# A change to a kernel

A Trainium2 kernel in Tile. Each change is traced through the code before it is run; then its result is given, and at the end why.

## The inputs

From the reference program:

~~~python
D_MODEL = 1024
BATCH = 1
SEQ = 1024
DEPTH = 1
N_MIXERS = 3
RMS_EPS = 1e-6
BLOCK = 128
NEG = -1e30
SWA_HEAD_DIM = 64
SWA_HEADS = D_MODEL // SWA_HEAD_DIM
SWA_KV_HEADS = SWA_HEADS // 8
SWA_GROUP = SWA_HEADS // SWA_KV_HEADS
WINDOW = 128
SB_HEAD_DIM = 64
SB_HEADS = D_MODEL // SB_HEAD_DIM
RET_QK_DIM = 256
RET_HEADS = D_MODEL // RET_QK_DIM
RET_V_DIM = 2 * RET_QK_DIM
D_FF = 4 * D_MODEL
N_A = len(range(0, DEPTH, N_MIXERS))
N_B = len(range(1, DEPTH, N_MIXERS))
N_C = len(range(2, DEPTH, N_MIXERS))
kernel_name = "hybrid_swa_stickbreak_retnet_trunk"
_drawn_inputs = setup_inputs
def setup_inputs(seed: int = 0) -> dict:
    key = jax.random.key(seed)
    ks = jax.random.split(key, 16)
    def dense(k, shape):
        return jax.random.normal(k, shape, jnp.float32) * (shape[-2] ** -0.5)
    def gain(k, shape):
        return 1.0 + 0.02 * jax.random.normal(k, shape, jnp.float32)
    swa_qkv_dim = (SWA_HEADS + 2 * SWA_KV_HEADS) * SWA_HEAD_DIM
    ret_in_dim = 2 * RET_HEADS * RET_QK_DIM + 2 * RET_HEADS * RET_V_DIM
    return {
        "x": jax.random.normal(ks[0], (BATCH, SEQ, D_MODEL), jnp.float32),
        "attn_norm": gain(ks[1], (DEPTH, D_MODEL)),
        "mlp_norm": gain(ks[2], (DEPTH, D_MODEL)),
        "final_norm": gain(ks[3], (D_MODEL,)),
        "swa_w_qkv": dense(ks[4], (N_A, D_MODEL, swa_qkv_dim)),
        "swa_sinks": 0.5 * jax.random.normal(ks[5], (N_A, SWA_HEADS), jnp.float32),
        "swa_w_o": dense(ks[6], (N_A, SWA_HEADS * SWA_HEAD_DIM, D_MODEL)),
        "sb_w_qkv": dense(ks[7], (N_B, D_MODEL, 3 * SB_HEADS * SB_HEAD_DIM)),
        "sb_w_o": dense(ks[8], (N_B, SB_HEADS * SB_HEAD_DIM, D_MODEL)),
        "ret_w_in": dense(ks[9], (N_C, D_MODEL, ret_in_dim)),
        "ret_w_o": dense(ks[10], (N_C, RET_HEADS * RET_V_DIM, D_MODEL)),
        "mlp_w_up": dense(ks[11], (DEPTH, D_MODEL, D_FF)),
        "mlp_w_down": dense(ks[12], (DEPTH, D_FF, D_MODEL)),
    }
def setup_inputs(seed=0):
    import zlib
    import numpy as np
    out = dict(_drawn_inputs(seed))
    spreads = {}
    factors = {'attn_norm': 5.903, 'mlp_norm': 8.462, 'final_norm': 26.979, 'swa_sinks': 82.082}
    for name, (base, spread) in spreads.items():
        noise = np.random.default_rng([zlib.crc32(name.encode()), seed]).standard_normal(out[name].shape)
        drawn = base * np.exp(spread * noise) if base else spread * noise
        out[name] = __import__('jax').numpy.asarray(drawn.astype(out[name].dtype))
    for name, factor in factors.items():
        out[name] = (out[name] * factor).astype(out[name].dtype)
    return out
~~~

## The kernel

This version passes the check below. Parts that the changes do not touch are left out, as marked.

~~~python
import numpy as np
import concourse.bass as bass
import concourse.tile as tile
from concourse import mybir
F32 = mybir.dt.float32
F32R = mybir.dt.float32r
I32 = mybir.dt.int32
AF = mybir.ActivationFunctionType
ALU = mybir.AluOpType
AX = mybir.AxisListType
PSUM = bass.MemoryType.PSUM
P = 128
T = 1024
DM = 1024
KT = DM // P
H = 16
# ... lines 17 to 24 stand in the diff
RATE = 5.05
SCALE = HD ** -0.5
class Ordered:
    def __init__(self, tc, engine):
        self.tc, self.engine, self.ordered, self.prev = tc, engine, False, None
    def __getattr__(self, name):
        method = getattr(self.engine, name)
        def emit(*args, **kw):
            ins = method(*args, **kw)
            if self.ordered and self.prev is not None:
                self.tc.add_manual_dep(
                    ins.ins, self.prev,
                    mybir.DependencyInfo(mybir.DependencyClass.NoSync, mybir.DependencyReason.DATA), reason="order")
            self.prev = ins.ins.name if self.ordered else None
            return ins
        return emit
class Item:
    def __init__(self, first, second):
        self.steps = [first, second] if first else [second]
    def run(self):
        while self.steps:
            self.steps.pop(0)()
def trunk(tc, xT, gains, wqkv, wo, wup, wdn, bias_d, sinks_d, ident_d, mask_d, outT):
    nc = tc.nc
    v, s, g, pe = (Ordered(tc, e) for e in (nc.vector, nc.scalar, nc.gpsimd, nc.tensor))
    const = tc.alloc_tile_pool(name="const", bufs=1)
    big = tc.alloc_tile_pool(name="big", bufs=1)
    pmm = tc.alloc_tile_pool(name="pmm", bufs=2, space=PSUM)
    def atile(dt, name):
        return big.tile([P, 1024], dt, tag="A", name=name, bufs=16)
    def qtile(dt, name):
        return big.tile([P, 1024], dt, tag="Q", name=name, bufs=8)
    def otile(dt, name):
        return big.tile([P, 1024], dt, tag="O", name=name, bufs=6)
    def wtile(dt, name):
        return big.tile([P, 1024], dt, tag="W", name=name, bufs=6)
    def rtile(name):
        return big.tile([P, 1024], F32, tag="R", name=name, bufs=3)
    def mmtile(name):
        return pmm.tile([P, 512], F32, tag="mm", name=name)
    ident = const.tile([P, P], F32, name="ident")
    ones = const.tile([P, P], F32, name="ones")
    mask = const.tile([P, P], I32, name="mask")
    gn = const.tile([P, 3, KT], F32, name="gn")
    sinks = const.tile([P, KT, 4], F32, name="sinks")
    rq = const.tile([P, NB], F32, name="rq")
    eps = const.tile([P, 1], F32, name="eps")
    v.memset(ones, 1.0)
    v.memset(eps, EPS)
    def mm(out, lhsT, rhs, start, stop, **kw):
        pe.matmul(out, lhsT=lhsT, rhs=rhs, start=start, stop=stop, **kw)
    def tr(out, in_):
        pe.transpose(out, in_, ident)
    def wsplit(raw, hi, lo, sl):
        s.copy(hi[:, sl], raw[:, sl])
        v.tensor_tensor(lo[:, sl], raw[:, sl], hi[:, sl].bitcast(F32), op=ALU.subtract)
    def wload(src, alloc, name):
        raw = rtile(f"{name}_r")
        nc.sync.dma_start(raw, src)
        hi = alloc(F32R, f"{name}_h")
        lo = alloc(F32R, f"{name}_l")
        wsplit(raw, hi, lo, slice(0, 1024))
        return hi, lo
    def mm3(ps, w, x, sl, first, last):
        wh, wl = w
        xh, xl = x
        mm(ps, wh, xh[:, sl], first, False)
        mm(ps, wh, xl[:, sl], False, False)
        mm(ps, wl, xh[:, sl], False, last)
    def wsl(w, i):
        return w[0][:, i * P:(i + 1) * P], w[1][:, i * P:(i + 1) * P]
    def colsum(ps, sq, n, first, last):
        for b in range(n):
            mm(ps[:, b:b + 1], sq[:, b * P:(b + 1) * P], ones[:, 0:1], first and b == 0, last and b == n - 1,
               skip_group_check=True)
    def rstd(ps, n, name):
        st = const.tile([P, 4, NB], F32, tag="st", name=f"{name}_st", bufs=3)
        var, y0, b_, y = (st[:, i, 0:n] for i in range(4))
        s.activation(y, ps[:, 0:n], AF.Sqrt, bias=eps, scale=1.0 / DM)
        v.tensor_scalar(var, ps[:, 0:n], 1.0 / DM, EPS, op0=ALU.mult, op1=ALU.add)
        v.reciprocal(y0, y)
        v.tensor_tensor(b_, y0, y0, op=ALU.mult)
        v.scalar_tensor_tensor(b_, b_, -0.5, var, op0=ALU.mult, op1=ALU.mult)
        v.scalar_tensor_tensor(y, b_, 1.5, y0, op0=ALU.add, op1=ALU.mult)
        return y
    def diag(rn, b0, n, dg):
        v.tensor_tensor(dg[:, 0:n * P].rearrange("p (b c) -> p b c", b=n), ident.unsqueeze(1).to_broadcast([P, n, P]),
                        rn[:, b0:b0 + n].unsqueeze(2).to_broadcast([P, n, P]), op=ALU.mult)
    def bcast(n, ps, dg):
        mm(ps[:, 0:n * P], ones, dg[:, 0:n * P], True, True)
    att = tc.alloc_tile_pool(name="att", bufs=1)
    patt = tc.alloc_tile_pool(name="patt", bufs=1, space=PSUM)
    pe.ordered = True
    s.activation(rq, ones[:, 0:NB], AF.Square)
    warm = patt.tile([P, 512], F32, tag="pt", name="warm")
    for i in range(WARM):
        mm(warm[:, 0:P], ones, ones, True, True)
# ... lines 122 to 124 left out
    psk = patt.tile([P, 4, 256], F32, tag="S", name="psk", bufs=2)
    psv = patt.tile([P, 4, 256], F32, tag="S", name="psv", bufs=2)
    psk = psk.rearrange("p a b -> p (a b)")
    psv = psv.rearrange("p a b -> p (a b)")
    ssq, rbc = otile(F32, "ssq"), otile(F32, "rbc")
    HALVES = (slice(0, 512), slice(512, 1024))
    wkv = [(rtile(f"{n}_r"), wtile(F32R, f"{n}_h"), wtile(F32R, f"{n}_l")) for n in ("wk", "wv")]
    def kvpart(i, sl):
        raw, hi, lo = wkv[i]
        nc.sync.dma_start(raw[:, sl], wqkv[8 + i][:, sl])
        wsplit(raw, hi, lo, sl)
    xr = [qtile(F32, f"xr{k}") for k in range(KT)]
    sqs = {0: ssq}
    def squares(k):
        if k:
            sqs[k] = big.tile([P, 1024], F32, tag="PP", name=f"sq{k}", bufs=4)
        s.activation(sqs[k], xr[k], AF.Square)
        if 0 < k < 5:
            g.tensor_tensor(ssq, ssq, sqs[k], op=ALU.add)
        if k > 5:
            v.tensor_tensor(sqs[5], sqs[5], sqs[k], op=ALU.add)
        if k == KT - 1:
            v.tensor_tensor(ssq, ssq, sqs[5], op=ALU.add)
    n1_ps = small("pt", "n1_ps")
    rn = None
    for k in range(KT):
        xh = atile(F32R, f"xh{k}")
        xl = atile(F32R, f"xl{k}")
        for sl in HALVES if k == 0 else (slice(0, 1024),):
            nc.sync.dma_start(xr[k][:, sl], xT[:, k, sl])
            if k == 0 and sl.start == 0:
                nc.sync.dma_start(gn, gains)
                kvpart(0, slice(0, 256))
            s.activation(xh[:, sl], xr[k][:, sl], AF.Copy, scale=gn[:, 0, k:k + 1])
            v.scalar_tensor_tensor(xl[:, sl], xr[k][:, sl], gn[:, 0, k:k + 1], xh[:, sl].bitcast(F32),
                                   op0=ALU.mult, op1=ALU.subtract)
        for ka, sl in ((1, slice(256, 512)), (2, slice(512, 1024))):
            if k == ka:
                kvpart(0, sl)
                kvpart(1, sl)
        if k == 0:
            kvpart(1, slice(0, 256))
# ... lines 167 to 172 left out
        xg.append((xh, xl))
        if k == KT - 1:
            squares(k - 1)
            squares(k)
        for ps, w in ((psk, wkv[0]), (psv, wkv[1])):
            for sl in HALVES:
                mm3(ps[:, sl], wsl(w[1:], k), xg[k], sl, k == 0, k == KT - 1)
            if k == KT - 1 and rn is None:
                colsum(n1_ps, ssq, NB, True, True)
                rn = rstd(n1_ps, NB, "n1")
    qst, o_t, live, wts = {}, {}, {}, {}
# ... lines 184 to 186 left out
    jobs = [("q", m) for m in range(KT)] + [("o", mp) for mp in range(4)]
    def item(queue, first, second):
        it = Item(first, second)
        queue.append(it)
        return it
    def misc(n, any_=True):
        while later:
            it = later.pop(0)
            if it.steps:
                it.steps.pop(0)()
        while n and (evq or (any_ and prq)):
            it = (evq or prq).pop(0)
            if it.steps:
                it.steps.pop(0)()
                later.append(it)
# ... lines 202 to 205 left out
    def prepare(j):
# ... lines 207 to 209 left out
        raw = rtile(f"w{j}_r")
        nc.sync.dma_start(raw, wqkv[m] if kind == "q" else wo[0, m])
        hi, lo = wtile(F32R, f"w{j}_h"), wtile(F32R, f"w{j}_l")
        wts[j] = (hi, lo, [item(
            prq, lambda sl=sl: s.copy(hi[:, sl], raw[:, sl]),
            lambda sl=sl: v.tensor_tensor(lo[:, sl], raw[:, sl], hi[:, sl].bitcast(F32), op=ALU.subtract))
            for sl in HALVES])
    halves_out = []
    def fill_steps():
        for j, (kind, m) in enumerate(jobs):
            if kind == "q":
# ... lines 221 to 223 left out
                a, b = qtile(F32R, f"qa{m}"), qtile(F32R, f"qb{m}")
                qst[m] = (a, b, [])
            else:
                prepare(j + 1)
                if m == 0:
                    for i in range(KT):
                        hm = atile(F32, f"h{i}")
                        nc.sync.dma_start(hm, xT[:, i])
                        h.append(hm)
            hi, lo, its = wts[j]
            flush(its)
            groups = [(m, hf, KT) for hf in range(2)] if kind == "q" else [
                (2 * m + mi, hf, 4) for mi in range(2) for hf in range(2)]
            for mo, hf, nk in groups:
                if len(halves_out) > 1:
                    flush(halves_out.pop(0))
                ps = mmtile(f"f{j}_{mo}_{hf}")
                sl = HALVES[hf]
                for k in range(nk):
                    if kind == "q":
                        w, x = wsl((hi, lo), k), xg[k]
                    else:
                        w, x = wsl((hi, lo), (mo % 2) * 4 + k), o_t[k]
                    mm3(ps, w, x, sl, k == 0, k == nk - 1)
                    if k < nk - 1:
                        yield
                if kind == "q":
                    def hi_part(ps=ps, sl=sl, a=a, b=b):
                        s.copy(a[0:64, sl], ps[0:64])
                        s.copy(b[64:128, sl], ps[64:128])
                    def lo_part(ps=ps, sl=sl, a=a, b=b):
                        v.tensor_tensor(a[64:128, sl], ps[0:64], a[0:64, sl].bitcast(F32), op=ALU.subtract)
                        v.tensor_tensor(b[0:64, sl], ps[64:128], b[64:128, sl].bitcast(F32), op=ALU.subtract)
                    its = [item(evq, hi_part, lo_part)]
                    qst[m][2].append(its)
                else:
                    its = [item(evq, None, lambda ps=ps, sl=sl, mo=mo: v.tensor_tensor(
                        h[mo][:, sl], ps, h[mo][:, sl], op=ALU.add))]
                halves_out.append(its)
                yield
    filler = fill_steps()
    def fill(n):
        for _ in range(n):
            if next(filler, 0) == 0:
                return False
        return True
    def u_sinks(u):
        pr, b = divmod(u, 4)
        if b == 0:
            bias = att.tile([P, 2, P], F32, tag="bias", name=f"bias{pr}", bufs=2)
            nc.sync.dma_start(bias, bias_d[pr])
            live["bias", pr] = bias
        t = att.tile([P, 4, P + 1], F32, tag="t", name=f"t{u}", bufs=4)
        sm = att.tile([P, 3, 4], F32, tag="sm", name=f"sm{u}", bufs=4)
# ... lines 278 to 281 left out
    def u_scores(u):
        pr, b = divmod(u, 4)
        kg = pr // 4
        S = patt.tile([P, 4, 256], F32, tag="S", name=f"S{u}", bufs=2)
# ... lines 286 to 288 left out
        for bl in range(2):
            n = 2 * b + bl
            k0 = max(n - 1, 0) * P
            for hd in range(2):
                q = qst[pr][hd][:, n * P:(n + 1) * P]
                i = 2 * bl + hd
                mm(S[:, i], q, KH[kg][:, k0:k0 + 256], True, False)
                mm(S[:, i], q, KL[kg][:, k0:k0 + 256], False, True)
    def u_take(u):
        b = u % 4
        S, tm = live["S", u], live["t", u][:, :, 0:P]
        if b:
            s.copy(tm, S[:, :, 0:P])
            v.copy_predicated(tm, mask_b, S[:, :, P:2 * P])
        else:
            s.copy(tm[:, 2:4], S[:, 2:4, 0:P])
            v.copy_predicated(tm[:, 0:2], mask_b[:, 0:2], S[:, 0:2, 0:P])
            v.copy_predicated(tm[:, 2:4], mask_b[:, 2:4], S[:, 2:4, P:2 * P])
    def u_bias(u):
        pr, b = divmod(u, 4)
        tm = live["t", u][:, :, 0:P]
        for bl in range(2):
            n = 2 * b + bl
            v.scalar_tensor_tensor(tm[:, 2 * bl:2 * bl + 2], tm[:, 2 * bl:2 * bl + 2], rq[:, n:n + 1],
                                   live["bias", pr], op0=ALU.mult, op1=ALU.add)
    def u_max(u):
        v.tensor_reduce(live["sm", u][:, 0], live["t", u], axis=AX.X, op=ALU.max, negate=True)
# ... lines 316 to 319 left out
    def u_norm(u):
        tm, sm = live["t", u][:, :, 0:P], live["sm", u]
        v.reciprocal(sm[:, 2], sm[:, 1])
        g.tensor_tensor(tm, tm, sm[:, 2].unsqueeze(2).to_broadcast([P, 4, P]), op=ALU.mult)
# ... lines 324 to 329 left out
    def u_split(u):
        pt = live["pt", u]
        hl = att.tile([P, 2, 512], F32R, tag="hl", name=f"hl{u}", bufs=2)
        live["hl", u] = hl
        s.copy(hl[:, 0], pt)
        v.tensor_tensor(hl[:, 1], pt, hl[:, 0].bitcast(F32), op=ALU.subtract)
    def u_masks(u):
        hl = live["hl", u]
        cp = []
        for nm_, co, op_ in (("cur", 1, ALU.is_ge), ("prv", -1, ALU.is_gt)):
            m_ = big.tile([P, 1024], F32R, tag="PP", name=f"{nm_}{u}", bufs=4).rearrange("p (a c) -> p a c", a=2)
            g.affine_select(out=m_.rearrange("p a (h q) -> p (a h) q", h=4),
                            in_=hl.bitcast(F32).rearrange("p a (h q) -> p (a h) q", h=4),
                            pattern=[[0, 8], [co, P]], compare_op=op_, fill=0.0,
                            base=0, channel_multiplier=-co)
            cp.append(m_)
        live["cp", u] = cp
    def u_values(u):
# ... lines 348 to 358 left out
        for i, (bl, n, m_, x) in enumerate(terms):
            mm(pv[:, bl].rearrange("p h q -> p (h q)"), VV[n][:, kg].rearrange("p a d -> p (a d)"),
               m_[:, x, bl * 256:bl * 256 + 256], i == 0, i == len(terms) - 1, skip_group_check=True)
    def u_low(u):
        pv = live["pv", u]
        c = att.tile([P, 256], F32, tag="c", name=f"c{u}", bufs=2).rearrange("p (a q) -> p a q", a=2)
        live["c", u] = c
        s.copy(c[0:64], pv[64:128, :, 0])
        s.copy(c[64:128], pv[0:64, :, 1])
    def u_sum(u):
        pv, c = live["pv", u], live["c", u]
        for hd in range(2):
            rows = slice(hd * 64, hd * 64 + 64)
            v.tensor_tensor(c[rows], pv[rows, :, hd], c[rows], op=ALU.add)
    def u_high(u):
        pr, b = divmod(u, 4)
        if b == 0:
            alloc = otile if pr < 3 else ktile if pr == 3 else wtile if pr == 4 else atile
            o_t[pr] = (alloc(F32R, f"oh{pr}"), alloc(F32R, f"ol{pr}"))
        s.copy(o_t[pr][0][:, b * 256:b * 256 + 256], live["c", u].rearrange("p a q -> p (a q)"))
    def u_rest(u):
        pr, b = divmod(u, 4)
        hi, lo = (x[:, b * 256:b * 256 + 256] for x in o_t[pr])
        v.tensor_tensor(lo, live["c", u].rearrange("p a q -> p (a q)"), hi.bitcast(F32), op=ALU.subtract)
    def ktile(dt, name):
        return big.tile([P, 1024], dt, tag="K", name=name, bufs=4)
# ... lines 385 to 387 left out
    dg1 = [otile(F32, f"dg1_{hf}") for hf in range(2)]
    for hf in range(2):
        diag(rn, hf * 4, 4, dg1[hf])
    v.tensor_scalar(rq, rn, SCALE, None, op0=ALU.mult)
    kf, vT = otile(F32, "kf"), otile(F32, "vT")
    s.copy(vT, psv)
    fill(Q0)
    for hf in range(2):
        ps = small(("pv", "pt")[hf], f"n1_{hf}")
        bcast(4, ps, dg1[hf])
        s.copy(rbc[:, HALVES[hf]], ps)
        v.tensor_tensor(kf[:, HALVES[hf]], psk[:, HALVES[hf]], rbc[:, HALVES[hf]], op=ALU.mult)
    def kprep(kg, queue):
        kh = big.tile([P, 1024], F32R, tag="K", name=f"kh{kg}", bufs=4)
        kl = big.tile([P, 1024], F32R, tag="K", name=f"kl{kg}", bufs=4)
        src = slice(kg * 64, kg * 64 + 64)
        oth = slice(64 - kg * 64, 128 - kg * 64)
        def one(sl):
            s.copy(kh[src, sl], kf[src, sl])
            s.copy(kh[oth, sl], kh[src, sl].bitcast(F32))
        def two(sl):
            v.tensor_tensor(kl[src, sl], kf[src, sl], kh[src, sl].bitcast(F32), op=ALU.subtract)
            v.tensor_copy(kl[oth, sl], kl[src, sl].bitcast(F32))
        KH.append(kh)
        KL.append(kl)
        return [item(queue, lambda sl=sl: one(sl), lambda sl=sl: two(sl)) for sl in HALVES]
    def vprep(n):
        ps = small(("pt", "pv")[n % 2], f"vt{n}")
        tr(ps[:, 0:P], vT[:, n * P:(n + 1) * P])
        vv = att.tile([P, 2, 2, 64], F32R, name=f"vv{n}")
        pv_ = ps[:, 0:P].rearrange("p (g d) -> p g d", g=2)
        s.activation(vv[:, :, 0], pv_, AF.Copy, scale=rn[:, n:n + 1])
        v.scalar_tensor_tensor(vv[:, :, 1], pv_, rn[:, n:n + 1], vv[:, :, 0].bitcast(F32),
                               op0=ALU.mult, op1=ALU.subtract)
        VV.append(vv)
    flush(kprep(0, []))
    fill(8 - Q0)
    for n in range(NB):
        fill(1)
        misc(1)
        vprep(n)
    NU = 4 * KT
    for u in range(3):
        u_sinks(u)
    kprep(1, prq)
    for e in (v, s, g):
        e.ordered = True
    due = 0.0
    for i in range(-2, NU + 2):
        n3 = [0, 0, 0]
        for x in range(3):
            due += RATE / 3
            n3[x] = int(due)
            due -= n3[x]
        on = lambda u: 0 <= u < NU
        if on(i + 2):
            u_scores(i + 2)
        if on(i - 2):
            u_sum(i - 2)
        if on(i + 1):
            u_exp(i + 1, (0, 1))
        misc(1, False)
        fill(n3[0])
        if on(i + 2):
            u_take(i + 2)
        if on(i - 2):
            u_high(i - 2)
        if on(i + 1):
            u_exp(i + 1, (2, 3))
        if on(i):
            u_transpose(i)
        if on(i - 2):
            u_rest(i - 2)
        if on(i + 2):
            u_bias(i + 2)
        if on(i + 1):
            u_norm(i + 1)
        if on(i):
            u_split(i)
            u_masks(i)
        if on(i + 2):
            u_max(i + 2)
        misc(1)
        fill(n3[1])
        misc(1 + (len(prq) > 2))
        if on(i - 1):
            u_values(i - 1)
            u_low(i - 1)
        misc(1, False)
        fill(n3[2])
        if on(i + 3) and i + 3 > 2:
            u_sinks(i + 3)
    while fill(1):
        misc(1)
# ... lines 482 to 644 stand in the diff
    const.release()
def kernel(**inputs):
    import concourse.bacc as _bacc
    from concourse.bass_utils import run_bass_kernel_spmd as _run
    a = {n: np.asarray(x) for n, x in inputs.items()}
    x = a["x"].reshape(T, DM)
    arrays = {
        "xT": x.T.reshape(KT, P, T).transpose(1, 0, 2),
# ... lines 653 to 660 stand in the diff
    dist = idx[:, None] - idx[None, :]
    dist = np.where(dist >= 0, dist, dist + P).astype(np.float32)
    slopes = np.exp2(np.float32(-8.0) * np.arange(1, H + 1, dtype=np.float32) / np.float32(H))
    bias = -slopes[:, None, None] * dist
    arrays["bias"] = bias.reshape(KT, 2, P, P).transpose(0, 2, 1, 3)
    arrays["ident"] = np.eye(P, dtype=np.float32)
    arrays["mask"] = (idx[None, :] <= idx[:, None]).astype(np.int32)
    arrays = {n: np.ascontiguousarray(x) for n, x in arrays.items()}
    nc = _bacc.Bacc("TRN2", target_bir_lowering=False, num_devices=1, dynamic_dma_scratch_size=1024)
    d = {n: nc.dram_tensor(n, x.shape, mybir.dt.from_np(x.dtype), kind="ExternalInput").ap() for n, x in arrays.items()}
    out = nc.dram_tensor("outT", (P, KT, T), F32, kind="ExternalOutput").ap()
    with tile.TileContext(nc) as tc:
        trunk(tc, d["xT"], d["gains"], d["wqkv"], d["wo"], d["wup"], d["wdn"], d["bias"], d["sinks"],
              d["ident"], d["mask"], out)
    r = _run(nc, [arrays], core_ids=[0])
    return np.ascontiguousarray(r.results[0]["outT"].transpose(2, 1, 0).reshape(1, T, DM))
~~~

## The check

Each version is built for the chip and then run in the instruction-level simulator with its race detector on. The run must end, and the outputs must be finite and agree with the reference within bounds. A version can fail by a data race, a semaphore race, a deadlock, NaN or inf, wrong values, a read of memory that it has not written, or a refusal by the build. The simulator fills memory that was never written with NaN and refuses most reads of bytes that still belong to an earlier tile. Tile gives a tile its slot at its first write; tiles of one tag take their slots in the order in which the code first writes them, while other ready work may be reordered; a deadlock over slots is found when the kernel is built.

## Change 1, to the kernel above

~~~diff
--- before.py
+++ after.py
@@ -17,8 +17,7 @@
 HD = 64
 NB = T // P
 DFF = 4096
-NCH = 8
-FJ = 4
+NG = DFF // (2 * P)
 EPS = 1e-6
 WARM = 9
 Q0 = 4
@@ -482,163 +481,359 @@
     misc(100)
     for e in (v, s, g):
         e.ordered = False
-    def oproj1(done):
-        ws = [wload(wo[1, 0], wtile, "wo1_0")]
-        oo = [o_t[4 + kk] for kk in range(4)]
-        for mp in range(4):
-            w = ws[mp]
-            if mp < 3:
-                ws.append(wload(wo[1, mp + 1], wtile, f"wo1_{mp + 1}"))
-            for m in (2 * mp, 2 * mp + 1):
-                ps = [mmtile(f"o1_{m}_{hf}") for hf in range(2)]
-                for hf in range(2):
-                    for kk in range(4):
-                        mm3(ps[hf], wsl(w, (m % 2) * 4 + kk), oo[kk], HALVES[hf], kk == 0, kk == 3)
-                    v.tensor_tensor(h[m][:, HALVES[hf]], ps[hf], h[m][:, HALVES[hf]], op=ALU.add)
-                done(m)
     patt.release()
     att.release()
     mlp = tc.alloc_tile_pool(name="mlp", bufs=1)
-    pml = tc.alloc_tile_pool(name="pml", bufs=6, space=PSUM)
-    cnt = [0]
-    def bank(name):
-        cnt[0] += 1
-        if cnt[0] % 4 == 0:
+    dram = tc.alloc_tile_pool(name="dram", bufs=1, space=bass.MemoryType.DRAM)
+    pml = tc.alloc_tile_pool(name="pml", bufs=1, space=PSUM)
+    BANKS = {"X": 3, "Z": 1, "Y": 2}
+    def bank(tag, name):
+        if tag == "mm":
             return mmtile(name)
-        return pml.tile([P, 512], F32, tag="mm", name=name)
-    def dtile(dt, name):
-        return mlp.tile([P, 1024], dt, tag="W", name=name, bufs=4)
-    def xtile(dt, name):
-        return mlp.tile([P, 1024], dt, tag="X", name=name, bufs=2)
-    u = []
-    ssq2 = xtile(F32, "ssq2")
-    def norm2(m):
-        alloc = qtile if m < 4 else otile if m < 7 else atile
-        uh, ul = alloc(F32R, f"uh{m}"), alloc(F32R, f"ul{m}")
-        u.append((uh, ul))
-        s.activation(uh, h[m], AF.Copy, scale=gn[:, 1, m:m + 1])
-        v.scalar_tensor_tensor(ul, h[m], gn[:, 1, m:m + 1], uh.bitcast(F32), op0=ALU.mult, op1=ALU.subtract)
-        if m == 0:
-            s.activation(ssq2, h[m], AF.Square)
+        return pml.tile([P, 512], F32, tag=tag, name=name, bufs=BANKS[tag])
+    def pptile(dt, name):
+        return big.tile([P, 1024], dt, tag="PP", name=name, bufs=4)
+    def two(tile_):
+        return tile_.rearrange("p (a c) -> p a c", a=2)
+    def temp(name):
+        return mlp.tile([P, 2, 512], F32, tag="t4", name=name, bufs=6)
+    def sqtile(name):
+        return mlp.tile([P, 512], F32, tag="sq", name=name, bufs=4)
+    def split1(src, alloc, name):
+        t = two(alloc(F32R, name))
+        s.copy(t[:, 0], src)
+        v.tensor_tensor(t[:, 1], src, t[:, 0].bitcast(F32), op=ALU.subtract)
+        return t[:, 0], t[:, 1]
+    def split2(src, alloc, name):
+        hi, lo = two(alloc(F32R, f"{name}_h")), two(alloc(F32R, f"{name}_l"))
+        s.copy(hi, src)
+        v.tensor_tensor(lo, src, hi.bitcast(F32), op=ALU.subtract)
+        return [(hi[:, i], lo[:, i]) for i in range(2)]
+    def mm3b(ps, w, x, c, first, last):
+        (wh, wl), (xh, xl) = w, x
+        c = slice(c * P, c * P + P)
+        mm(ps, wh[:, c], xh, first, False, skip_group_check=True)
+        mm(ps, wh[:, c], xl, False, False, skip_group_check=True)
+        mm(ps, wl[:, c], xh, False, last, skip_group_check=True)
+    hd = dram.tile([KT, P, T], F32, name="hd")
+    hid = dram.tile([7, NG // 2, P, 2, 512], F32, name="hid")
+    stat = {}
+    def stat_sum(hf):
+        ps = bank("Y", f"n2s{hf}")
+        parts = stat.pop(("sq", hf))
+        for i, sq in enumerate(parts):
+            colsum(ps, sq, 4, i == 0, i == len(parts) - 1)
+        rn2 = rstd(ps, 4, f"n2_{hf}")
+        dg = sqtile(f"dg2_{hf}")
+        diag(rn2, 0, 4, dg)
+        stat["dg", hf] = dg
+    def stat_bcast(hf):
+        ps = bank("Y", f"n2b{hf}")
+        bcast(4, ps, stat.pop(("dg", hf)))
+        return ps
+    def square(m, hf):
+        sl = HALVES[hf]
+        sq = sqtile(f"sq2_{m}_{hf}")
+        s.activation(sq, h[m][:, sl], AF.Square)
+        parts = stat.setdefault(("sq", hf), [])
+        if m in (0, 6, 7):
+            parts.append(sq)
         else:
-            sq = xtile(F32, f"sq2_{m}")
-            s.activation(sq, h[m], AF.Square)
-            (g if m < 5 else v).tensor_tensor(ssq2, ssq2, sq, op=ALU.add)
-    oproj1(norm2)
-    rbc2 = mlp.tile([P, 1024], F32, name="rbc2")
-    n2 = {}
-    def colsum2():
-        ps = bank("n2_ps")
-        colsum(ps, ssq2, NB, True, True)
-        rn2 = rstd(ps, NB, "n2")
-        n2["dg"] = [xtile(F32, f"dg2_{hf}") for hf in range(2)]
-        for hf in range(2):
-            diag(rn2, hf * 4, 4, n2["dg"][hf])
-    def bcast2():
-        for hf in range(2):
-            ps = bank(f"n2_{hf}")
-            bcast(4, ps, n2["dg"][hf])
-            s.copy(rbc2[:, HALVES[hf]], ps)
-    def up_evac(ps2, hh, hl):
-        for hf in range(2):
-            sl = HALVES[hf]
-            a = mlp.tile([P, 512], F32, tag="a", name=f"a{cnt[0]}_{hf}", bufs=2)
-            v.scalar_tensor_tensor(a, ps2[hf], 0.0, rbc2[:, sl], op0=ALU.max, op1=ALU.mult)
-            v.tensor_tensor(a, a, a, op=ALU.mult)
-            s.copy(hh[:, sl], a)
-            v.tensor_tensor(hl[:, sl], a, hh[:, sl].bitcast(F32), op=ALU.subtract)
-    for c in range(NCH):
-        last = c == NCH - 1
-        hid = []
-        for j in range(FJ):
-            f = c * FJ + j
-            w = wload(wup[f], wtile, f"wu{f}")
-            if c % 2 == 0:
-                hh = big.tile([P, 1024], F32R, tag="K", name=f"hh{f}", bufs=4)
-                hl = big.tile([P, 1024], F32R, tag="PP", name=f"hl{f}", bufs=4)
+            (g if m < 5 else v).tensor_tensor(parts[0], parts[0], sq, op=ALU.add)
+    x1, XP = [], {}
+    def norm_first(rb):
+        for i in range(4):
+            xt = temp(f"x1_{i}")
+            for e in range(2):
+                m = 2 * i + e
+                v.scalar_tensor_tensor(xt[:, e], h[m][:, HALVES[0]], gn[:, 1, m:m + 1], rb, op0=ALU.mult, op1=ALU.mult)
+            x1.append(xt)
+            XP["b11", i], XP["b21", i] = split2(xt, qtile, f"xb{i}")
+    def norm_second(rb):
+        xtile = [lambda dt, n: atile(dt, n)] * 16 + [lambda dt, n: ktile(dt, n)] * 4
+        def alloc(dt, name):
+            return xtile.pop(0)(dt, name)
+        tt = {}
+        for i in range(4):
+            xt, ta = temp(f"x2_{i}"), temp(f"ta{i}")
+            for e in range(2):
+                m = 2 * i + e
+                v.scalar_tensor_tensor(xt[:, e], h[m][:, HALVES[1]], gn[:, 1, m:m + 1], rb, op0=ALU.mult, op1=ALU.mult)
+                nc.sync.dma_start(hd[m], h[m])
+            v.tensor_tensor(ta[:, 1], xt[:, 0], x1[i][:, 0], op=ALU.subtract)
+            v.tensor_tensor(ta[:, 0], xt[:, 1], ta[:, 1], op=ALU.subtract)
+            XP["t2", i], XP["t1", i] = split2(ta, alloc, f"xt{i}")
+            XP["b22", i] = split1(xt[:, 1], alloc, f"xc{i}")
+            g.tensor_tensor(x1[i][:, 0], ta[:, 0], x1[i][:, 0], op=ALU.subtract)
+            g.tensor_tensor(x1[i][:, 1], x1[i][:, 1], ta[:, 0], op=ALU.subtract)
+            tt[i] = x1[i]
+            XP["t3", i], XP["t4", i] = split2(tt[i], alloc, f"xu{i}")
+    def ring():
+        tags, n = [wtile] * 6 + [otile] * 6, [0]
+        def alloc(dt, name):
+            n[0] += 1
+            return tags[(n[0] - 1) % 12](dt, name)
+        return alloc
+    walloc = ring()
+    WU = {}
+    def up_first(p, alloc):
+        raw = two(rtile(f"wu{p}a"))
+        nc.sync.dma_start(raw, wup[p, 0])
+        WU["a11", p], WU["a12", p] = split2(raw, alloc, f"wa{p}")
+        return raw
+    def up_rest(p, raw=None):
+        if raw is None:
+            raw = two(rtile(f"wu{p}c"))
+            nc.sync.dma_start(raw, wup[p, 0])
+        rw = two(rtile(f"wu{p}b"))
+        nc.sync.dma_start(rw, wup[p, 1])
+        sa, sb = temp(f"sa{p}"), temp(f"sb{p}")
+        g.tensor_tensor(sb[:, 0], raw[:, 0], rw[:, 0], op=ALU.subtract)
+        g.tensor_tensor(sa[:, 0], rw[:, 1], sb[:, 0], op=ALU.subtract)
+        g.tensor_tensor(sa[:, 1], rw[:, 0], rw[:, 1], op=ALU.add)
+        WU["s2", p], WU["s1", p] = split2(sa, walloc, f"ws{p}")
+        g.tensor_tensor(sb[:, 1], raw[:, 1], sa[:, 0], op=ALU.subtract)
+        WU["a22", p] = split1(rw[:, 1], walloc, f"wb{p}")
+        WU["s3", p], WU["s4", p] = split2(sb, walloc, f"wt{p}")
+    PS, OUT = {}, {}
+    TERM = {1: ("a11", "b11"), 2: ("a12", "b21"), 3: ("s4", "b22"), 4: ("a22", "t4"),
+            5: ("s1", "t1"), 6: ("s2", "t2"), 7: ("s3", "t3")}
+    def relu2(out, a):
+        v.scalar_tensor_tensor(out, a, 0.0, a, op0=ALU.max, op1=ALU.mult)
+    def up_product(n, p):
+        wn, xn = TERM[n]
+        key = {1: "X", 6: "X", 7: "X", 4: "X", 2: "Z", 5: "Y", 3: "Y"}[n]
+        first, last = n in (1, 2, 5), n in (4, 2, 3)
+        if first:
+            PS[key, p] = bank(key, f"u{key}{p}")
+        ps = PS[key, p]
+        for i in range(4):
+            mm3b(ps, WU[wn, p], XP[xn, i], i, first and i == 0, last and i == 3)
+        if n == 1:
+            OUT["a", p] = two(pptile(F32, f"oa{p}"))
+        elif n == 6:
+            OUT["b", p] = temp(f"ob{p}")
+        elif n == 7:
+            OUT["d", p] = temp(f"od{p}")
+        elif n == 4:
+            OUT["c", p] = temp(f"oc{p}")
+        c11, c22 = OUT["a", p][:, 0], OUT["a", p][:, 1]
+        def store(i, ap):
+            nc.sync.dma_start(hid[i - 1, p // 2][:, p % 2], ap)
+        if n == 1:
+            s.copy(c11, ps)
+        elif n == 2:
+            v.tensor_tensor(c11, ps, c11, op=ALU.add)
+            relu2(c11, c11)
+            store(2, c11)
+        elif n == 6:
+            s.copy(OUT["b", p][:, 0], ps)
+        elif n == 7:
+            d1 = OUT["d", p][:, 0]
+            s.copy(c22, ps)
+            v.tensor_tensor(c22, PS["Y", p], c22, op=ALU.add)
+            relu2(c22, c22)
+            store(5, c22)
+            v.tensor_tensor(d1, c11, c22, op=ALU.add)
+            store(1, d1)
+        elif n == 4:
+            c21, d4 = OUT["c", p][:, 0], OUT["c", p][:, 1]
+            s.activation(c21, ps, AF.Relu)
+            s.activation(c21, c21, AF.Square)
+            v.tensor_tensor(d4, c21, c11, op=ALU.subtract)
+            store(4, d4)
+            g.tensor_tensor(c21, c21, c22, op=ALU.add)
+            store(7, c21)
+        elif n == 3:
+            c12, d6 = OUT["b", p][:, 0], OUT["b", p][:, 1]
+            v.tensor_tensor(c12, ps, c12, op=ALU.add)
+            relu2(c12, c12)
+            v.tensor_tensor(d6, c11, c12, op=ALU.add)
+            store(6, d6)
+            g.tensor_tensor(c12, c12, c22, op=ALU.subtract)
+            store(3, c12)
+    early = [lambda dt, n: otile(dt, n)] * 6
+    def ealloc(dt, name):
+        return early.pop(0)(dt, name)
+    woa = [wtile] * 4 + [pptile] * 4
+    def wo_load(mp):
+        return wload(wo[1, mp], lambda dt, n: woa.pop(0)(dt, n), f"wo1_{mp}")
+    ws = [wo_load(mp) for mp in range(4)]
+    for p in range(3):
+        up_first(p, ealloc)
+    rb = None
+    for hf in range(2):
+        for m in range(KT):
+            ps = mmtile(f"o1_{m}_{hf}")
+            for kk in range(4):
+                mm3(ps, wsl(ws[m // 2], (m % 2) * 4 + kk), o_t[4 + kk], HALVES[hf], kk == 0, kk == 3)
+            v.tensor_tensor(h[m][:, HALVES[hf]], ps, h[m][:, HALVES[hf]], op=ALU.add)
+            square(m, hf)
+            if hf == 1 and m == 1:
+                stat_sum(0)
+            if hf == 1 and m == 3:
+                norm_first(stat_bcast(0))
+    up_product(1, 0)
+    stat_sum(1)
+    up_product(2, 0)
+    up_product(1, 1)
+    rb = stat_bcast(1)
+    norm_second(rb)
+    up_rest(0)
+    up_product(2, 1)
+    up_product(1, 2)
+    up_product(2, 2)
+    order = [(6, 0), (5, 0), (7, 0), (6, 1), (4, 0), (3, 0), (5, 1), (7, 1), (6, 2), (4, 1), (3, 1), (5, 2), (7, 2)]
+    for p in range(2, NG):
+        nxt = p + 1
+        if p > 2:
+            order += [(6, p), (5, p), (7, p)]
+        order += ([(1, nxt)] if nxt < NG else []) + [(4, p)] + ([(2, nxt)] if nxt < NG else []) + [(3, p)]
+    up_rest(1)
+    for n, p in order:
+        if n == 6 and p == 1:
+            up_rest(2)
+        if (n == 6 and p > 1):
+            if p + 1 < NG:
+                up_rest(p + 1, up_first(p + 1, walloc))
+        up_product(n, p)
+    A11, A12, A21, A22 = range(4)
+    DOWN = {1: (A11, A22, ALU.add), 4: (A22, None, None), 5: (A11, A12, ALU.add), 7: (A12, A22, ALU.subtract),
+            2: (A21, A22, ALU.add), 3: (A11, None, None), 6: (A21, A11, ALU.subtract)}
+    INTO = {1: ((0, 0, 1), (1, 1, 1)), 4: ((0, 0, 1), (1, 0, 1)), 5: ((0, 0, -1), (0, 1, 1)), 7: ((0, 0, 1),),
+            2: ((1, 0, 1), (1, 1, -1)), 3: ((0, 1, 1), (1, 1, 1)), 6: ((1, 1, 1),)}
+    SEQ = (1, 4, 5, 7, 2, 3, 6)
+    h = []
+    for m in range(KT):
+        hm = atile(F32, f"hr{m}")
+        nc.sync.dma_start(hm, hd[m])
+        h.append(hm)
+    def operands(n, gg, alloc):
+        a, b, op = DOWN[n]
+        xr_ = two(ktile(F32, f"hr{n}_{gg}"))
+        nc.sync.dma_start(xr_, hid[n - 1, gg])
+        wr = two(rtile(f"wd{n}_{gg}"))
+        nc.sync.dma_start(wr, wdn[a, gg])
+        if op is not None:
+            w2 = two(pptile(F32, f"we{n}_{gg}"))
+            nc.sync.dma_start(w2, wdn[b, gg])
+            wr_, wr = wr, temp(f"wf{n}_{gg}")
+            g.tensor_tensor(wr[:, 0], wr_[:, 0], w2[:, 0], op=op)
+            g.tensor_tensor(wr[:, 1], wr_[:, 1], w2[:, 1], op=op)
+        return split2(wr, alloc, f"dw{n}_{gg}"), split2(xr_, alloc, f"dx{n}_{gg}")
+    fin = {}
+    def sumsq(key, parts, hf, cols, eng):
+        for m in parts:
+            if key not in fin:
+                fin[key] = sqtile(f"ssq3{key}")[:, 0:cols.stop - cols.start]
+                s.activation(fin[key], h[m][:, cols], AF.Square)
             else:
-                alloc = atile if j < 3 else xtile
-                hh, hl = alloc(F32R, f"hh{f}"), alloc(F32R, f"hl{f}")
-            ps2 = [bank(f"u{f}_{hf}") for hf in range(2)]
-            order = [(0, 0, 8), (1, 0, 8)] if f else [(0, 0, 7), (1, 0, 7), (0, 7, 8), (1, 7, 8)]
-            for i, (hf, ka, kb) in enumerate(order):
-                for k in range(ka, kb):
-                    mm3(ps2[hf], wsl(w, k), u[k], HALVES[hf], k == 0, k == KT - 1)
-                if f == 1 and i == 0:
-                    bcast2()
-            if f == 0:
-                colsum2()
-                held = (ps2, hh, hl)
-            elif f == 1:
-                up_evac(*held)
-                up_evac(ps2, hh, hl)
-                pe.ordered = False
+                sq = sqtile(f"sq3_{key}_{m}")[:, 0:cols.stop - cols.start]
+                s.activation(sq, h[m][:, cols], AF.Square)
+                eng.tensor_tensor(fin[key], fin[key], sq, op=ALU.add)
+    def finish(t0, t1, sums, tags):
+        sl, n = slice(t0, t1), t1 - t0
+        nb = n // P
+        ps_s = bank(tags[0], f"n3_{t0}")
+        for i, sq in enumerate(sums):
+            colsum(ps_s, sq, nb, i == 0, i == len(sums) - 1)
+        rn3 = rstd(ps_s, nb, f"n3_{t0}")
+        yield
+        dg = sqtile(f"dg{t0}")
+        end = t1 == T
+        out = [temp(f"out{t0}_{i}") for i in range(4)]
+        oms = [out[m // 2][:, m % 2, 0:n] for m in range(KT)]
+        for m in range(KT):
+            s.activation(oms[m], h[m][:, sl], AF.Copy, scale=gn[:, 2, m:m + 1])
+        diag(rn3, 0, nb, dg)
+        ps = bank(tags[1], f"n3b_{t0}")
+        bcast(nb, ps, dg)
+        if end:
+            rb3 = ps[:, 0:n]
+        else:
+            rb3 = sqtile(f"rb{t0}")[:, 0:n]
+            s.copy(rb3, ps[:, 0:n])
+        yield
+        for m in range(KT):
+            (v if end else g).tensor_tensor(oms[m], oms[m], rb3, op=ALU.mult)
+            if m % 2:
+                nc.sync.dma_start(outT[:, m - 1:m + 1, sl], out[m // 2][:, :, 0:n])
+    def evac(n, ps4, c0, c1):
+        for mp, ps in enumerate(ps4):
+            for mb, hf, sign in INTO[n]:
+                m = 2 * mp + mb
+                dst = h[m][:, hf * 512 + c0:hf * 512 + c1]
+                if sign > 0:
+                    v.tensor_tensor(dst, ps, dst, op=ALU.add)
+                else:
+                    v.tensor_tensor(dst, dst, ps, op=ALU.subtract)
+    def step(ps4, w, x, g_, order_):
+        for mp in order_:
+            mm3b(ps4[mp], w, x, mp, g_ == 0, g_ == NG - 1)
+    for k, n in enumerate(SEQ[:-1]):
+        tags = ("X", "X", "X", "Z") if k % 2 == 0 else ("Y", "Y", "mm", "mm")
+        ps4 = [bank(t, f"d{n}_{mp}") for mp, t in enumerate(tags)]
+        for gg in range(NG // 2):
+            wv_, xv_ = operands(n, gg, walloc)
+            for e in range(2):
+                step(ps4, wv_[e], xv_[e], 2 * gg + e, range(4))
+        evac(n, ps4, 0, 512)
+    sumsq("a", range(KT), 0, HALVES[0], g)
+    sumsq("b", range(0, KT, 2), 1, HALVES[1], g)
+    n = SEQ[-1]
+    keep = []
+    last_tags = [wtile] * 6 + [otile] * 6 + [qtile] * 8 + [atile] * 8 + [pptile, pptile, ktile, ktile]
+    banks = [bank("X", f"d{n}_{i}") for i in range(3)] + [bank("Z", f"d{n}_3")]
+    ps_q = [[banks[2 * q + mp // 2][:, (mp % 2) * 256:(mp % 2) * 256 + 256] for mp in range(4)] for q in range(2)]
+    def lalloc(dt, name):
+        return last_tags.pop(0)(dt, name)
+    todo = [finish(0, 512, [fin["a"]], ("Y", "Y"))]
+    def mmq(q, e_w, e_x, g_, mp):
+        (wh, wl), (xh, xl) = e_w, e_x
+        c, tq = slice(mp * P, mp * P + P), slice(q * 256, q * 256 + 256)
+        first, last = g_ == 0 and mp % 2 == 0, g_ == NG - 1
+        ps = ps_q[q][mp]
+        mm(ps, wh[:, c], xh[:, tq], first, False, skip_group_check=True)
+        mm(ps, wh[:, c], xl[:, tq], False, False, skip_group_check=True)
+        mm(ps, wl[:, c], xh[:, tq], False, last, skip_group_check=True)
+    for gg in range(NG // 2):
+        wv_, xv_ = operands(n, gg, lalloc)
+        for e in range(2):
+            keep.append((wv_[e], xv_[e]))
+            for mp in range(4):
+                mmq(0, wv_[e], xv_[e], 2 * gg + e, mp)
+        if gg in (2, 4, 6):
+            next(todo[0], None)
+    q0 = slice(512, 768)
+    evac(n, ps_q[0], 0, 256)
+    sumsq("c", (1, 3, 5, 7), 1, q0, v)
+    todo = [finish(512, 768, [fin["b"][:, 0:256], fin["c"]], ("Y", "Y"))]
+    sq7 = []
+    for mp in (0, 1, 2, 3):
+        for g_ in range(NG):
+            w_, x_ = keep[g_]
+            if mp % 2 == 0:
+                mmq(1, w_, x_, g_, mp)
             else:
-                up_evac(ps2, hh, hl)
-            hid.append((hh, hl))
-        if not last:
-            for mp in range(4):
-                w = wload(wdn[c, mp], dtile, f"wd{c}_{mp}")
-                for mi in range(2):
-                    m = 2 * mp + mi
-                    for hf in range(2):
-                        sl = slice(hf * 512, hf * 512 + 512)
-                        ps = bank(f"d{c}_{m}_{hf}")
-                        for j in range(FJ):
-                            mm3(ps, wsl(w, mi * 4 + j), hid[j], sl, j == 0, j == FJ - 1)
-                        v.tensor_tensor(h[m][:, sl], ps, h[m][:, sl], op=ALU.add)
+                (wh, wl), (xh, xl) = w_, x_
+                c, tq = slice(mp * P, mp * P + P), slice(256, 512)
+                ps = ps_q[1][mp]
+                mm(ps, wh[:, c], xh[:, tq], False, False, skip_group_check=True)
+                mm(ps, wh[:, c], xl[:, tq], False, False, skip_group_check=True)
+                mm(ps, wl[:, c], xh[:, tq], False, g_ == NG - 1, skip_group_check=True)
+        if mp < 3:
+            next(todo[0], None)
+        dst = h[2 * mp + 1][:, 768:1024]
+        v.tensor_tensor(dst, ps_q[1][mp], dst, op=ALU.add)
+        if mp < 3:
+            sumsq("d", (2 * mp + 1,), 1, slice(768, 1024), v)
         else:
-            pe.ordered = True
-            ws = [wload(wdn[c, mp], dtile if mp < 2 else wtile, f"wd{c}_{mp}") for mp in range(4)]
-            todo = []
-            def finish(t0, t1, ps_s, sq):
-                sl, n = slice(t0, t1), t1 - t0
-                nb = n // P
-                colsum(ps_s, sq, nb, False, True)
-                rn3 = rstd(ps_s, nb, f"n3_{t0}")
-                yield
-                dg = otile(F32, f"dg{t0}")
-                ps = bank(f"n3b_{t0}")
-                tag, bufs = {0: ("Q", 8), 512: ("PP", 4), 768: ("A", 16)}[t0]
-                out = [big.tile([P, 2, 512], F32, tag=tag, name=f"out{t0}_{i}", bufs=bufs) for i in range(4)]
-                oms = [out[m // 2][:, m % 2, 0:n] for m in range(KT)]
-                end = t1 == T
-                for m in range(KT):
-                    s.activation(oms[m], h[m][:, sl], AF.Copy, scale=gn[:, 2, m:m + 1])
-                diag(rn3, 0, nb, dg)
-                bcast(nb, ps, dg)
-                rb3 = ps[:, 0:n] if end else dg[:, 512:512 + n]
-                if not end:
-                    s.copy(rb3, ps[:, 0:n])
-                yield
-                for m in range(KT):
-                    (v if end else g).tensor_tensor(oms[m], oms[m], rb3, op=ALU.mult)
-                    if m % 2:
-                        nc.sync.dma_start(outT[:, m - 1:m + 1, sl], out[m // 2][:, :, 0:n])
-            for t0, t1 in ((0, 512), (512, 768), (768, 1024)):
-                sl = slice(t0, t1)
-                n = t1 - t0
-                ssq3 = big.tile([P, 512], F32, tag="K", name=f"ssq{t0}", bufs=4)[:, 0:n]
-                ps_s = bank(f"n3_{t0}")
-                for m in range(KT):
-                    ps = bank(f"d{c}_{m}_{t0}")
-                    for j in range(FJ):
-                        mm3(ps[:, 0:n], wsl(ws[m // 2], (m % 2) * 4 + j), hid[j], sl, j == 0, j == FJ - 1)
-                    v.tensor_tensor(h[m][:, sl], ps[:, 0:n], h[m][:, sl], op=ALU.add)
-                    if m == 0:
-                        s.activation(ssq3, h[m][:, sl], AF.Square)
-                    else:
-                        sq = big.tile([P, 512], F32, tag="K", name=f"sq3_{m}_{t0}", bufs=4)[:, 0:n]
-                        s.activation(sq, h[m][:, sl], AF.Square)
-                        if m < KT - 1:
-                            v.tensor_tensor(ssq3, ssq3, sq, op=ALU.add)
-                    if m in (1, 4, 6) and todo:
-                        next(todo[0], None)
-                todo = [finish(t0, t1, ps_s, sq)]
-                colsum(ps_s, ssq3, n // P, True, False)
-            for _ in todo[0]:
-                pass
+            sq = sqtile("sq3_last")[:, 0:256]
+            s.activation(sq, dst, AF.Square)
+    for _ in finish(768, 1024, [fin["b"][:, 256:512], fin["d"], sq], ("mm", "mm")):
+        pass
     pml.release()
+    dram.release()
     mlp.release()
     pmm.release()
     big.release()
@@ -653,8 +848,9 @@
         "gains": np.stack([a["attn_norm"][0], a["mlp_norm"][0], a["final_norm"]]).reshape(3, KT, P).transpose(2, 0, 1),
         "wqkv": a["swa_w_qkv"][0].reshape(KT, P, 10, P).transpose(2, 1, 0, 3).reshape(10, P, 1024),
         "wo": a["swa_w_o"][0].reshape(2, 4, P, 4, 2, P).transpose(0, 3, 2, 4, 1, 5).reshape(2, 4, P, 1024),
-        "wup": a["mlp_w_up"][0].reshape(KT, P, DFF // P, P).transpose(2, 1, 0, 3).reshape(DFF // P, P, 1024),
-        "wdn": a["mlp_w_down"][0].reshape(NCH, FJ, P, 4, 2, P).transpose(0, 3, 2, 4, 1, 5).reshape(NCH, 4, P, 1024),
+        "wup": a["mlp_w_up"][0].reshape(4, 2, P, NG, 2, P).transpose(3, 4, 2, 1, 0, 5).reshape(NG, 2, P, 2, 512),
+        "wdn": a["mlp_w_down"][0].reshape(NG // 2, 2, 2, P, 4, 2, P).transpose(5, 2, 0, 3, 1, 4, 6).reshape(
+            4, NG // 2, P, 2, 512),
         "sinks": np.broadcast_to(a["swa_sinks"][0].reshape(1, KT, 1, 2), (P, KT, 2, 2)).reshape(P, KT, 4),
     }
     idx = np.arange(P)
~~~

### Trace

1. Hunks in order.
 - Constants: `NCH`, `FJ` go and `NG = 16` comes.
 - Pools after attention: `mlp` holds `t4` x6 and `sq` x4, `dram` holds `hd` and `hid`, `pml` holds X3, Z1, Y2.
 - Helpers: `split1/2`, `mm3b`, norm statistics per token half, then `norm_first`, `norm_second`, the W/O ring and `up_product`.
 - Driver: output projection by half, `order`, down products over `SEQ`, last product in two 256-column quarters, `finish`.
 - Host: new `wup` and `wdn` layouts.

2. Space. The old `mlp` took W 4x4096 + X 2x4096 + rbc2 4096 + a 2x2048 = 32768 B. The new one takes 6x4096 + 4x2048 = 32768 B. `big` keeps its 47 tiles and `const` is unchanged, so the sum does not move. PSUM is 2 + 3 + 1 + 2 = 8 banks, exactly the number the Trainium skill gives. The pools release in the order pml, dram, mlp.

3. Layouts. `wup` becomes [p, nb, row, e, i*P]; the contraction block is m = 2i+e, matching `x1[i][:, e]`. `wdn` becomes [mb*2+nb, gg, row, e, mp*P]; with p = 2gg+e it matches `hid[i-1, p//2][:, p%2]`, and the output m = 2mp+mb matches `evac`.

4. Up algebra. `sb0` = A11-A21, `sa0` = A22-sb0 = A21+A22-A11, `sa1` = A21+A22, `sb1` = A12-sa0. On the other side `ta1` = B12-B11, `ta0` = B22-ta1, `x1_0` = ta0-B11 = B22-B12, `x1_1` = B21-ta0. Is the sign of product 4 wrong? Bank X adds it to P1+P6+P7, and C21 needs minus A22(ta0-B21), which is plus A22(B21-ta0). The sign holds. C11 = X1+Z, C22 = X(1,6,7)+P5, and C12 = (P1+P6)+P5+P3 also hold.

5. Down algebra. The stored operands are 2: c11, 5: c22, 1: c11+c22, 4: c21-c11, 7: c21+c22, 6: c11+c12, 3: c12-c22. With `DOWN` and `INTO` these are Strassen's seven products. C11 = M1+M4-M5+M7 and C22 = M1-M2+M3+M6 both come out of `INTO`.

6. Partial reads. `s.copy(c11, ps)` reads X between products 1 and 6. The Trainium skill's PSUM page allows a synchronised mid-group read, and Tile orders the same-bank pair. `first` is true only for 1, 2, 5, one group per tile and bank. Product 7 reads Y in the code before product 3 adds to it: (7,0) stands before (3,0), and for p > 2 too.

7. Shared banks at the end. `first = g_ == 0 and mp % 2 == 0` clears a bank once; mp odd then finds its columns' bits clear and overwrites, which is the idiom on that page with disjoint columns. In the second quarter mp 1 uses start False after mp 0 finished, so its columns are still clear, while mp 0's read and mp 1's writes are ordered by bank. Closed.

8. A slots in `norm_second`. At entry h holds 8 and `o_t[5..7]` hold 6, the latter free once projection ends. Each i takes 5 tiles. By i=2 there are 15 new tiles, but h6 and h7 leave only 14 slots. Does `xu2_l` hang? It waits for h6, whose last readers are the i=3 `scalar_tensor_tensor` and the `hd[6]` DMA. Those need only `x2_3` in `t4`, where `x1_0`, `x1_1`, `x2_2` and `ta2` are free. `v` and `s` have `ordered = False`, so this ready work can go ahead. The 16th tile takes h7's slot, and the last four go to K. No cycle.

9. sq slots. After half 0, parts 0, 6, 7 are held; `sq2_0_1` fills the fourth. `sq2_1_1` waits for `stat_sum(0)`, written after it in code. Its colsum reads only older squares and follows o1_1_1 on the PE queue, so the wait ends. At the end, b, d, dg512, rb512 are four; `sq3_d_3` takes dg's slot after the broadcast matmul.

10. Early weight slots. `ws` takes W 4 (`o_t[4]` has 2) and PP 4; `up_first(0..2)` takes O 6. `up_rest(0)` takes W 1-5 after projection, and `up_rest(1)` takes one W and four O after (2,2) is issued. `up_rest(2)` takes two O and three W; the third W needs (4,0), which depends on nothing from `up_rest(2)`. `wt2_l` is first needed at (7,2), which comes later.

11. Middle and last trips of the ring. Before (6,p) with p > 2: first(p+1) 2 + rest(p+1) 5 + rest(p) 5 = 12, and any 12 consecutive ring tiles are 6 W and 6 O. The last trip p = 15 requests nothing. PP holds at most three `oa` early; X holds p0..p2, and (1,3) follows (4,0). Y for (5,2) follows (3,0). In `t4`, ob0, od0, sa2, sb2, ob1, oc0 are at most 6, and od0 and sa2 leave without further PE work.

12. Down slots. Each gg takes 4 of 12 ring tiles. X/X/X/Z alternates with Y/Y/mm/mm, so product 6 gets X and Z. `last_tags` has 6+6+8+8+4 = 32 entries for 8x4 kept tiles; A holds 8 `hr` + 8, and the final PP pair and K pair leave room for `we6_7` and `hr6_7`. `finish(0)` holds 4 of `t4`, leaving 2 for `wf`.

13. Final sums. "a" follows product 2, the last one into half 0. "b" takes even m after product 3; "c" covers odd m for 512:768; "d" covers 1, 3, 5 and `sq3_last` covers 7. The `finish` calls run three stages each (gg 2, 4, 6; mp 0, 1, 2), and the last drains.

14. Operands. Each vector op has at most one PSUM input; `g` touches only SBUF; DMAs touch SBUF and DRAM. DRAM reads of `hid` and `hd` follow stores to pool tiles that Tile tracks. `h = []` rebinds after `fill` is exhausted, and the host scaling is unchanged. Rounding grows through the added sums, yet each operand is still split high and low, so the error stays near fp32 size.

15. Weighing. No fault found. The riskiest place is the 15th A tile in step 8, closed by the unordered i=3 `scalar_tensor_tensor` and `dma_start(hd[m], h[m])`. A slot deadlock or the looser rounding are the residual doubts. The forecast is a pass.

Verdict before the run: it passes the check (chance of passing: 82 in 100).

### Result

The version passed the check. It also gave the right result on a Trainium2 chip.

## Why change 1 passed

A near version deadlocked:

~~~text
DeadlockException: Deadlock detected!
Tile wu1b_3471 (needed by I-3472, InstDMACopy from kernel.py::589) is waiting for a slot of tag 'R' of pool 'big' (bufs=3); all of that tag's slots are held by wu0b_3399, wu0c_3397, wu1c_3469.
Tile x2_0_3313 (needed by I-3315, InstTensorScalarPtr from kernel.py::32) is waiting for a slot of tag 't4' of pool 'mlp' (bufs=6); all of that tag's slots are held by sna0_3248, sna1_3305, x1_0_3141, x1_1_3148, x1_2_3155, x1_3_3162.
If the tiles on a line above must be live at the same time, raise bufs= for their tag or give some of them another tag.
  line 862, in kernel: with tile.TileContext(nc) as tc:
~~~

From that version to this one (the hunks that bear on the fault; 3 others are left out):

~~~diff
--- before.py
+++ after.py
@@ -596,5 +596,5 @@
         WU["a22", p] = split1(rw[:, 1], walloc, f"wb{p}")
         WU["s3", p], WU["s4", p] = split2(sb, walloc, f"wt{p}")
-    PS, SN, OUT = {}, {}, {}
+    PS, OUT = {}, {}
     TERM = {1: ("a11", "b11"), 2: ("a12", "b21"), 3: ("s4", "b22"), 4: ("a22", "t4"),
             5: ("s1", "t1"), 6: ("s2", "t2"), 7: ("s3", "t3")}
@@ -611,39 +611,46 @@
             mm3b(ps, WU[wn, p], XP[xn, i], i, first and i == 0, last and i == 3)
         if n == 1:
-            SN[p] = temp(f"sna{p}"), temp(f"snb{p}")
-            OUT[p] = two(pptile(F32, f"oa{p}")), two(pptile(F32, f"ob{p}")), two(pptile(F32, f"oc{p}"))
-        (sna, snb), (oa, ob, oc) = SN[p], OUT[p]
-        c11, c22, c21, c12 = oa[:, 0], oa[:, 1], snb[:, 1], sna[:, 1]
+            OUT["a", p] = two(pptile(F32, f"oa{p}"))
+        elif n == 6:
+            OUT["b", p] = temp(f"ob{p}")
+        elif n == 7:
+            OUT["d", p] = temp(f"od{p}")
+        elif n == 4:
+            OUT["c", p] = temp(f"oc{p}")
+        c11, c22 = OUT["a", p][:, 0], OUT["a", p][:, 1]
         def store(i, ap):
             nc.sync.dma_start(hid[i - 1, p // 2][:, p % 2], ap)
         if n == 1:
-            s.copy(sna[:, 0], ps)
+            s.copy(c11, ps)
         elif n == 2:
-            v.tensor_tensor(sna[:, 0], ps, sna[:, 0], op=ALU.add)
-            relu2(c11, sna[:, 0])
+            v.tensor_tensor(c11, ps, c11, op=ALU.add)
+            relu2(c11, c11)
             store(2, c11)
         elif n == 6:
-            s.copy(sna[:, 1], ps)
+            s.copy(OUT["b", p][:, 0], ps)
         elif n == 7:
-            s.copy(snb[:, 0], ps)
-            v.tensor_tensor(snb[:, 0], PS["Y", p], snb[:, 0], op=ALU.add)
-            relu2(c22, snb[:, 0])
+            d1 = OUT["d", p][:, 0]
+            s.copy(c22, ps)
+            v.tensor_tensor(c22, PS["Y", p], c22, op=ALU.add)
+            relu2(c22, c22)
             store(5, c22)
-            v.tensor_tensor(ob[:, 0], c11, c22, op=ALU.add)
-            store(1, ob[:, 0])
+            v.tensor_tensor(d1, c11, c22, op=ALU.add)
+            store(1, d1)
         elif n == 4:
-            s.activation(snb[:, 1], ps, AF.Relu)
-            v.tensor_tensor(c21, snb[:, 1], snb[:, 1], op=ALU.mult)
-            v.tensor_tensor(ob[:, 1], c21, c11, op=ALU.subtract)
-            store(4, ob[:, 1])
+            c21, d4 = OUT["c", p][:, 0], OUT["c", p][:, 1]
+            s.activation(c21, ps, AF.Relu)
+            s.activation(c21, c21, AF.Square)
+            v.tensor_tensor(d4, c21, c11, op=ALU.subtract)
+            store(4, d4)
             g.tensor_tensor(c21, c21, c22, op=ALU.add)
             store(7, c21)
         elif n == 3:
+            c12, d6 = OUT["b", p][:, 0], OUT["b", p][:, 1]
             v.tensor_tensor(c12, ps, c12, op=ALU.add)
             relu2(c12, c12)
-            v.tensor_tensor(oc[:, 0], c11, c12, op=ALU.add)
-            store(6, oc[:, 0])
-            g.tensor_tensor(oc[:, 1], c12, c22, op=ALU.subtract)
-            store(3, oc[:, 1])
+            v.tensor_tensor(d6, c11, c12, op=ALU.add)
+            store(6, d6)
+            g.tensor_tensor(c12, c12, c22, op=ALU.subtract)
+            store(3, c12)
     early = [lambda dt, n: otile(dt, n)] * 6
     def ealloc(dt, name):
~~~

At `norm_second` the four tiles `x1_0` to `x1_3` are live in tag `t4`, which has 6 slots. Each trip adds `x2_i` and `ta_i`, so the first trip needs exactly 6. But `up_product(1, 0)` and `up_product(1, 1)` are written before it. They stay out of `t4` because `n == 1` writes `OUT["a", p] = two(pptile(F32, f"oa{p}"))`, and `ob`, `od` and `oc` are made only at products 6, 7 and 4.

The near version did `s.copy(sna[:, 0], ps)` with `sna{p}` from `temp`. The message lists `sna0`, `sna1` and the four `x1` tiles as holding all six slots while `x2_0` waits. `sna0` could not leave: `c12 = sna[:, 1]` is written by product 6 and last read after product 3, and those need `t2` and `b22`, which `norm_second` makes from `x2`. That closes the cycle. The `R` line of the message most likely follows from it: `wu0b` and `wu0c` wait on `sa0` and `sb0`, which queue in `t4` behind `x2_0`.

The deciding rule is slot accounting per tag in first-write order, taken from the stated Tile behaviour and the message. In this version's run the build found no such cycle, and the chip result was right.

The trace in hindsight. The forecast was right. Step 8 comes nearest to the deciding place: it counts `t4` for `x2_3`, but not for `x2_0`, where four `x1` tiles plus `x2_0` and `ta0` already fill 6 slots. It never asks whether the products issued before `norm_second` hold `t4`. Step 11 counts `t4` only from product 6 on and places `oa` in PP without saying what that avoids. Step 15 named the 15th A tile as the riskiest place, while the near run broke in `t4`. The pass settles its two open doubts, a slot deadlock and the looser rounding, for the check's inputs. No verdict step rested on a left-out line.

To carry over. When a consumer is issued ahead of the block that produces its later operands, count each tag's live slots at that block's first new tile, including result tiles that stay open until a later product which depends on the block.
